# A change to a kernel

A Trainium2 kernel in Tile. Each change is traced through the code before it is run; then its result is given, and at the end why.

## The inputs

From the reference program:

~~~python
D_MODEL = 1024
BATCH = 1
SEQ = 256
DEPTH = 2
GRID_W = 64
CTX_LEN = 256
H_A = 4
DK_A = 128
DV_A = 128
CONV_K = 5
GDN_CHUNK = 64
HQ_B = 8
HKV_B = 2
GROUP_B = HQ_B // HKV_B
DH_B = 64
WINDOW = 128
WIN_BLOCK = 128
ROPE_BASE = 10000.0
H_C = 4
DK_C = 128
DV_C = 128
HGRN_CHUNK = 64
N_GROUPS = 4
EXPERTS_PER_GROUP = 8
N_EXPERTS = N_GROUPS * EXPERTS_PER_GROUP
TOP_K_IN_GROUP = 2
D_EXPERT = 512
MOE_BLOCK = 128
N_BRANCH = 3
DEEPNORM_ALPHA = (2 * DEPTH) ** 0.25
DEEPNORM_BETA = (8 * DEPTH) ** -0.25
LN_EPS = 1e-5
RMS_EPS = 1e-6
L2_EPS = 1e-6
MASK_VALUE = -1e30
F_FLOOR = 1e-30
A_QKV = 2 * H_A * DK_A + H_A * DV_A
IN_SIZES = (A_QKV, 2 * H_A, 2 * H_A, H_A * DV_A,
            HQ_B * DH_B, HKV_B * DH_B, HKV_B * DH_B,
            H_C * DK_C, 2 * H_C * DK_C, H_C * DV_C, H_C * DV_C,
            N_BRANCH * D_MODEL)
D_IN = sum(IN_SIZES)
IN_SPLIT_POINTS = tuple(int(v) for v in np.cumsum(IN_SIZES)[:-1])
F32 = jnp.float32
~~~

The reference program's inputs, by name, type and shape:

~~~text
x: float32 [1, 256, 1024]
c: float32 [1, 1024]
ctx: float32 [1, 256, 1024]
c_ctx: float32 [1024]
w_mod: float32 [2, 1024, 6144]
b_mod: float32 [2, 6144]
w_in: float32 [2, 1024, 8464]
conv_a: float32 [2, 5, 1536]
gdn_a_log: float32 [2, 2, 4]
gdn_dt_bias: float32 [2, 2, 4]
gdn_norm_w: float32 [2, 128]
attn_sink: float32 [2, 8]
hgrn_lb_logits: float32 [2, 2, 512]
hgrn_norm_w: float32 [2, 128]
w_branch_a: float32 [2, 512, 1024]
w_branch_b: float32 [2, 512, 1024]
w_branch_c: float32 [2, 512, 1024]
w_out: float32 [2, 1024, 1024]
ln1_g: float32 [2, 1024]
ln1_b: float32 [2, 1024]
ln2_g: float32 [2, 1024]
ln2_b: float32 [2, 1024]
w_group: float32 [2, 1024, 4]
b_group: float32 [2, 4]
w_router: float32 [2, 1024, 32]
b_router: float32 [2, 32]
w1: float32 [2, 32, 1024, 512]
w3: float32 [2, 32, 1024, 512]
w2: float32 [2, 32, 512, 1024]
~~~

## The kernel

This version passes the check below. Parts that the changes do not touch are left out, as marked.

~~~python
import math
from contextlib import ExitStack
import numpy as np
import concourse.bass as bass
import concourse.tile as tile
from concourse import mybir
from concourse.bass import ds
from concourse._compat import with_exitstack
F32 = mybir.dt.float32
F32R = mybir.dt.float32r
BF16 = mybir.dt.bfloat16
I32 = mybir.dt.int32
AF = mybir.ActivationFunctionType
OP = mybir.AluOpType
AX = mybir.AxisListType
PSUM = bass.MemoryType.PSUM
DRAM = bass.MemoryType.DRAM
P = 128
D = 1024
KD = D // P
T = 512
NB = T // P
CTX = 256
NLAYER = 2
NH = 4
HID = 512
NE = 32
NG = 4
EPG = 8
QKV = 1536
DIN = 8464
C_BETA = 1536
C_GA = 1552
C_BQ, C_BK, C_BV = 2064, 2576, 2704
C_CQ, C_CF, C_CI, C_CG = 2832, 3344, 4368, 4880
C_MG = 5392
ALPHA = (2 * NLAYER) ** 0.25
LN_EPS, RMS_EPS, L2_EPS = 1e-5, 1e-6, 1e-6
ORDER = ((0, 1, 2, 3), (1, 0, 3, 2))
LEVELS = (64, 32, 16, 8, 4, 2, 1)
RB = 64
N_CST = 5
CST_NAMES = ("ident", "ui", "li", "us", "ls")
# ... lines 44 to 48 left out
    lv = [(p // (2 * hb) == f // (2 * hb)) & (p // hb != f // hb) for hb in LEVELS[3:]] + [p == f]
# ... lines 50 to 63 left out
def backbone(ctx: ExitStack, tc: tile.TileContext, a, out, dbg=None, upto=None):
    nc = tc.nc
    dbg = dbg or {}
    def dump(name, src):
        if name in dbg:
            nc.sync.dma_start(dbg[name], src)
    const = ctx.enter_context(tc.tile_pool(name="const", bufs=1))
    wpool = ctx.enter_context(tc.tile_pool(name="wpool", bufs=4))
    dram = ctx.enter_context(tc.tile_pool(name="dscr", bufs=1, space=DRAM))
    psum = ctx.enter_context(tc.tile_pool(name="psum", bufs=1, space=PSUM))
    def ps_tile(shape, tag="mx", name="ps"):
        return psum.tile(shape, F32, tag=tag, name=name, bufs={"pj": 3, "mx": 4, "md": 1}[tag])
    mm = nc.tensor.matmul
    Q = [slice(32 * q, 32 * q + 32) for q in range(4)]
    cst = const.tile([P, N_CST, P], F32, name="cst")
    nc.sync.dma_start(cst, a["cst"])
    ident, ui, li, us, ls = [cst[:, i] for i in range(N_CST)]
    ones = const.tile([P, P], F32, name="ones")
    nc.vector.memset(ones, 1.0)
    X = const.tile([P, NB, D], F32, name="X")
    def transpose(o, i):
        nc.tensor.transpose(o, i, ident[:i.shape[0], :i.shape[0]])
    def rsqrt(pool, y, x, n, tag):
        t = pool.tile([P, n], F32, name="rq_t", tag="sm", bufs=6)
        h = pool.tile([P, n], F32, name="rq_h", tag="sm", bufs=6)
        nc.vector.tensor_scalar(y.bitcast(I32), x.bitcast(I32), 1, None, op0=OP.arith_shift_right)
        nc.vector.tensor_scalar(y.bitcast(I32), y.bitcast(I32), -1.0, float(0x5f3759df), op0=OP.mult, op1=OP.add)
        nc.vector.tensor_scalar(h, x, -0.5, None, op0=OP.mult)
        for _ in range(3):
            nc.vector.tensor_mul(t, y, y)
            nc.vector.tensor_mul(t, t, h)
            nc.vector.scalar_tensor_tensor(y, t, 1.5, y, op0=OP.add, op1=OP.mult)
    def bcast_rows(dst, src_row):
        nc.sync.dma_start(dst, src_row.partition_broadcast(P))
    def load_row(pool, name, src):
        t = pool.tile([P, D], F32, name=name)
        bcast_rows(t, src)
        return t
    def wtile(name="w"):
        return wpool.tile([P, 2048], F32, tag="hl", name=name)
    def rtile(name="raw"):
        return wpool.tile([P, 1024], F32, tag="raw", name=name)
    BOTH = (nc.gpsimd, nc.vector)
    def split_unit(kt, pieces, engines=(nc.gpsimd,)):
# ... lines 108 to 110 left out
        for piece in pieces:
            pn = sum(cn for _, cn in piece)
            rv = rtile()[:, :kt * pn].rearrange("p (k c) -> p k c", k=kt)
            o = 0
            for load, cn in piece:
                load(rv[:, :, o:o + cn])
                o += cn
            nc.scalar.activation(hr[:, :, off:off + pn], rv, AF.Copy)
# ... lines 119 to 122 left out
    def col_load(src, c0, cn):
        return (lambda dst: nc.sync.dma_start(dst, src[:, c0:c0 + cn].rearrange("(k p) c -> p k c", p=P))), cn
    def cols_unit(src, c0, n, kt=KD, engines=(nc.gpsimd,)):
        w = 128
        return split_unit(kt, [[col_load(src, c, min(w, c0 + n - c))] for c in range(c0, c0 + n, w)], engines)
    work = []
    state = {"unit": None}
    def enqueue(name, prepare, computes):
        u = {"name": name, "prepare": prepare, "w": None}
        for i, f in enumerate(computes):
            work.append((u, i == 0, f))
    def prepared(u):
        if u["w"] is None:
            u["w"] = u["prepare"]()
        return u["w"]
    def fill(n=1):
        for _ in range(min(n, len(work))):
            u, first, f = work.pop(0)
            w = prepared(u)
            if first:
                nxt = next((x for x, _, _ in work if x is not u), None)
                if nxt is not None:
                    prepared(nxt)
            f(w)
            bg(2)
    def need(*names):
        while any(u["name"] in names for u, _, _ in work):
            fill()
    def mm3(ps, st, mv, kt):
        for k in range(kt):
            mm(ps, st[0](k), mv[0](k), start=(k == 0), stop=False)
            mm(ps, st[0](k), mv[1](k), start=False, stop=False)
            mm(ps, st[1](k), mv[0](k), start=False, stop=(k == kt - 1))
    modT = [const.tile([P, 6, 2, KD], F32, name=f"modT{i}") for i in range(NLAYER)]
    bmT = [const.tile([P, 6, KD], F32, name=f"bmT{i}") for i in range(NLAYER)]
    mod_d = [{v: dram.tile([2, D], F32, name=f"mod_d{i}_{v}") for v in (2, 5)} for i in range(NLAYER)]
    sT = const.tile([P, KD, 32], F32, name="sT")
    lnT = const.tile([P, 4, NLAYER, KD], F32, name="lnT")
    def mod_prepare():
        with tc.tile_pool(name="modp", bufs=1) as pool:
            r = pool.tile([4 * NLAYER * KD, P], F32, name="lnr")
# ... lines 164 to 168 left out
            r = pool.tile([16, P], F32, name="cr")
            nc.sync.dma_start(r[0:8], a["c_ctx"].rearrange("(k p) -> k p", p=P))
            nc.sync.dma_start(r[8:16], a["c"].rearrange("b (k p) -> (b k) p", p=P))
            th = pool.tile([16, P], F32, name="cth")
# ... lines 173 to 179 left out
            for i in range(NLAYER):
                b = pool.tile([6 * KD, P], F32, name="bm", tag="bm")
# ... lines 182 to 187 left out
    def mod_steps(l, v, ahead=0):
        hold = {}
        def load(k):
            if k < KD and k not in hold:
                hold[k] = rtile("wmod")
                nc.sync.dma_start(hold[k], a["w_mod"][l, k * P:(k + 1) * P, v * D:(v + 1) * D])
        def step(k):
            if k == 0:
                hold["ps"] = ps_tile([P, 256], "md")
            for i in range(ahead + 1):
                load(k + i)
            w = hold[k]
            for j in range(4):
                mm(hold["ps"][32 * j:32 * j + 32, :], sT[:, k, :], w[:, j * 256:(j + 1) * 256],
                   start=(k == 0), stop=(k == KD - 1 and v not in mod_d[l]))
            if k == KD - 1:
                if v in mod_d[l]:
                    bias = rtile("bmod")
                    nc.sync.dma_start(bias[0:1], a["b_mod"][l, v * D:(v + 1) * D].rearrange("(o d) -> o d", o=1))
                    for j in range(4):
                        mm(hold["ps"][32 * j:32 * j + 32, :], ones[0:1, 0:32], bias[0:1, j * 256:(j + 1) * 256],
                           start=False, stop=True)
                finish()
        def finish():
            row = modp.tile([P, 256], F32, name="row", tag="row")
            nc.vector.tensor_copy(row, hold["ps"])
            if v in mod_d[l]:
                for j in range(4):
                    nc.scalar.dma_start(mod_d[l][v][:, j * 256:(j + 1) * 256], row[32 * j:32 * j + 2, :])
                return
            ps = ps_tile([P, 2, P])
            for x in range(2):
                transpose(ps[:, x], row[:, x * P:(x + 1) * P])
            for s in range(2):
                nc.vector.tensor_add(modT[l][:, v, s].rearrange("p (j x) -> p x j", x=2),
                                     ps.rearrange("p x (j m) -> p x j m", m=32)[:, :, :, s],
                                     bmT[l][:, v].rearrange("p (j x) -> p x j", x=2))
        return [lambda k=k: step(k) for k in range(KD)]
    modp = ctx.enter_context(tc.tile_pool(name="modrow", bufs=1))
    background = []
    def bg(n):
        for _ in range(min(n, len(background))):
            background.pop(0)()
    def mod_rows(pool, l, v, streams):
        t = {s: pool.tile([P, D], F32, name=f"mrow{v}_{s}") for s in streams}
        for s in streams:
            bcast_rows(t[s], mod_d[l][v][s])
        return t
    lbD = dram.tile([2, 2, HID], F32, name="lbD")
    def lower_bounds(pool):
        lg = pool.tile([2, 3, HID], F32, name="lg")
        nc.sync.dma_start(lg[:, 0:2], a["hgrn_lb_logits"])
        nc.vector.tensor_max(lg[:, 2], lg[:, 0], lg[:, 1])
        for i in range(2):
            nc.vector.tensor_sub(lg[:, i], lg[:, i], lg[:, 2])
            nc.scalar.activation(lg[:, i], lg[:, i], AF.Exp)
        nc.vector.tensor_add(lg[:, 2], lg[:, 0], lg[:, 1])
        nc.vector.reciprocal(lg[:, 2], lg[:, 2])
        nc.vector.tensor_mul(lg[:, 0], lg[:, 1], lg[:, 2])
        nc.vector.tensor_scalar(lg[:, 1], lg[:, 0], -1.0, 1.0, op0=OP.mult, op1=OP.add)
        nc.scalar.dma_start(lbD.rearrange("x d h -> d x h"), lg[:, 0:2])
    def scale_shift(l, vsh, norm=None):
        sc, sh = modT[l][:, vsh + 1], modT[l][:, vsh]
        if norm is None:
            return sc, sh
        nl, i = norm
        t = const.tile([P, 2, 2, KD], F32, name=f"ss{l}_{vsh}")
        full = [P, 2, KD]
        nc.gpsimd.tensor_mul(t[:, 0], sc, lnT[:, i, nl][:, None, :].to_broadcast(full))
        nc.gpsimd.tensor_mul(t[:, 1], sc, lnT[:, i + 1, nl][:, None, :].to_broadcast(full))
        nc.gpsimd.tensor_add(t[:, 1], t[:, 1], sh)
        return t[:, 0], t[:, 1]
    def x_T(b0, nb, k):
        ps = ps_tile([P, 512])
        for b in range(nb):
            transpose(ps[:, b * P:(b + 1) * P], X[:, b0 + b, k * P:(k + 1) * P])
        return ps[:, :nb * P]
    def normalise(bs):
        n = len(bs)
        mv = const.tile([P, n, 2], F32, name="bmv", tag="bmv", bufs=2)
        ve, r = [const.tile([P, n], F32, name="bve", tag="bve", bufs=4) for _ in range(2)]
        for i, b in enumerate(bs):
            st = const.tile([P, 2, 6], F32, name="bst", tag="bst", bufs=2)
# ... lines 271 to 275 left out
        nm = const.tile([P, n], F32, name="bnm", tag="bve", bufs=4)
# ... lines 277 to 279 left out
    def affine(eng, b, g_row, b_row):
        eng.tensor_mul(X[:, b], X[:, b], g_row)
        eng.tensor_add(X[:, b], X[:, b], b_row)
    mod_prepare()
    for v in (0, 1):
        for f in mod_steps(0, v):
            f()
    for b in range(NB):
        nc.sync.dma_start(X[:, b], a["ctx" if b < 2 else "x"][0, b % 2 * P:(b % 2 + 1) * P])
    for v in range(2, 6):
        background += mod_steps(0, v)
    for l in range(NLAYER):
        need_ctx = l < NLAYER - 1
        q0 = 0 if need_ctx else CTX
        blocks = range(q0 // P, NB)
        nq = T - q0
        yD = [dram.tile([HID, T], F32, name=f"yD{l}_{i}") for i in range(3)]
        gD = dram.tile([HID, T], F32, name=f"gaD{l}")
        cgD = dram.tile([HID, T], F32, name=f"gcD{l}")
        bD = dram.tile([768, T], F32, name=f"bD{l}")
        cqD = dram.tile([HID, T], F32, name=f"cqD{l}")
        cfD = dram.tile([T, 1024], F32, name=f"cfD{l}")
        ciD = dram.tile([T, HID], F32, name=f"ciD{l}")
        mgD = dram.tile([3 * D, T], F32, name=f"mgD{l}")
        aD = [[dram.tile([P, NH * P], F32, name=f"aD{l}_{d}_{c}") for c in range(NB)] for d in range(2)]
        proj = ExitStack()
        hpool = proj.enter_context(tc.tile_pool(name=f"hT{l}", bufs=1))
        stage = proj.enter_context(tc.tile_pool(name=f"stage{l}", bufs=3))
        hTr = hpool.tile([P, 2, KD, T], F32R, name="hT")
        ssc, ssh = scale_shift(l, 0, (l - 1, 2) if l else None)
        for s in range(2):
            for k in range(KD):
                tk = slice(s * CTX, s * CTX + CTX)
                ps = x_T(2 * s, 2, k)
                ht = stage.tile([P, CTX], F32, name="ht", tag="st")
                sc_, sh_ = ssc[:, s, k:k + 1], ssh[:, s, k:k + 1]
                nc.scalar.activation(ht, ps, AF.Identity, bias=sh_, scale=sc_)
                nc.vector.tensor_copy(hTr[:, 0, k, tk], ht)
                (nc.gpsimd if k % 2 else nc.vector).tensor_sub(hTr[:, 1, k, tk], ht, hTr[:, 0, k, tk])
        def proj_T(unit, off, n, t0, ps):
            hr, lr = unit
            mm3(ps, (lambda k: hr[:, k, off:off + n], lambda k: lr[:, k, off:off + n]),
                (lambda k: hTr[:, 0, k, t0:], lambda k: hTr[:, 1, k, t0:]), KD)
        def proj_tok(unit, n, b, ps):
            hr, lr = unit
            tk = slice(b * P, (b + 1) * P)
            mm3(ps, (lambda k: hTr[:, 0, k, tk], lambda k: hTr[:, 1, k, tk]),
                (lambda k: hr[:, k, :n], lambda k: lr[:, k, :n]), KD)
        BULK = BOTH
        def bulk_T(name, col_units, dst, t0, silu=False):
            def compute(unit, off, r0):
                ps = ps_tile([P, T], "pj")
                proj_T(unit, off, P, t0, ps[:, t0:])
                st = stage.tile([P, T], F32, name="st", tag="st")
                if silu:
                    nc.scalar.activation(st[:, t0:], ps[:, t0:], AF.Tanh, scale=0.5)
                    nc.vector.scalar_tensor_tensor(st[:, t0:], st[:, t0:], 1.0, ps[:, t0:], op0=OP.add, op1=OP.mult)
                    nc.sync.dma_start(dst[r0:r0 + P, t0:], st[:, t0:])
                else:
                    nc.scalar.activation(st[:, t0:], ps[:, t0:], AF.Copy)
                    nc.scalar.dma_start(dst[r0:r0 + P, t0:], st[:, t0:])
# ... lines 341 to 344 left out
        def units(c0, n):
            return [[[(c, P)], [(c + P, P)]] for c in range(c0, c0 + n, 256)]
        def bulk_tok(name, c0, n, dst):
            def compute(unit, u, bp):
                ps = ps_tile([P, 512], "pj")
                for b in range(2):
                    proj_tok(unit, 256, bp + b, ps[:, b * 256:(b + 1) * 256])
                st = stage.tile([P, 2, 256], F32, name="st", tag="st")
                nc.scalar.activation(st, ps.rearrange("p (b c) -> p b c", b=2), AF.Copy)
                nc.scalar.dma_start(dst[bp * P:(bp + 2) * P, u:u + 256].rearrange("(b p) c -> p b c", p=P), st)
            for u in range(0, n, 256):
                enqueue(name, lambda u=u: cols_unit(a["w_in"][l], c0 + u, 256, KD, BULK),
                        [lambda w, u=u, bp=bp: compute(w, u, bp) for bp in (0, 2)])
        def enqueue_bulk():
            bulk_T("A2", units(C_GA, HID), gD, q0, silu=True)
            bulk_T("B", [[[(C_BQ + 64 * h, 64), (C_BQ + 256 + 64 * h, 64)] for h in (g, g + 1)] for g in (0, 2)], bD, q0)
            bulk_T("B", units(C_BK, 256), bD[HID:], 0)
            bulk_T("C", units(C_CQ, HID), cqD, q0, silu=True)
            bulk_tok("C", C_CF, 1024, cfD)
            bulk_tok("C", C_CI, HID, ciD)
            bulk_T("C2", units(C_CG, HID), cgD, q0, silu=True)
            bulk_T("M", units(C_MG, 3 * D), mgD, q0)
        A = ExitStack()
        pa = A.enter_context(tc.tile_pool(name=f"A{l}", bufs=1))
        def tmp(shape, name="t", dt=F32):
            return pa.tile(shape, dt, name=name, tag="t", bufs=8)
        kT = pa.tile([P, NH, T], F32, name="kT")
        qT = pa.tile([P, NH, T], F32, name="qT")
        ktok = pa.tile([P, NB, NH, P], F32, name="ktok")
        vn = pa.tile([P, NB, NH, P], F32, name="vn")
        Pm = pa.tile([P, 32, P], F32, name="Pm")
        oaccs = {}
        S = pa.tile([P, 2, NH, P], F32, name="S")
        cw = pa.tile([P, 5, 12], F32, name="cw")
        nwA = pa.tile([P, 1], F32, name="nwA")
        ssk = pa.tile([P, NB, NH], F32, name="ssk")
        ssq = pa.tile([P, NB, NH], F32, name="ssq")
        nrm = pa.tile([P, NB, NH], F32, name="nrm")
        beta = pa.tile([P, 2, NB, NH], F32, name="beta")
        gg = pa.tile([P, 2, NB, NH], F32, name="gg")
        s1 = pa.tile([P, 2, NB, NH], F32, name="s1")
        s2 = pa.tile([P, 2, NB, NH], F32, name="s2")
        e3 = pa.tile([P, 3, 2, NB, NH], F32, name="e3")
        neg = pa.tile([P, 2, NB, NH], F32, name="neg")
# ... lines 389 to 395 left out
        def small_gates(unit):
# ... lines 397 to 407 left out
            al = pa.tile([P, 2, NH], F32, name="al")
            db = pa.tile([P, 2, NH], F32, name="db")
# ... lines 410 to 414 left out
            z, y, s, w, q = [pa.tile(n32, F32, name="sg", tag="sm", bufs=6) for _ in range(5)]
# ... lines 416 to 437 left out
        def key_scalars():
            n16 = [P, NB, NH]
            t = pa.tile(n16, F32, name="kn", tag="sm", bufs=6)
            nc.vector.tensor_scalar(t, ssk, L2_EPS, None, op0=OP.add)
            r = pa.tile(n16, F32, name="kr", tag="sm", bufs=6)
            rsqrt(pa, r.rearrange("p b h -> p (b h)"), t.rearrange("p b h -> p (b h)"), 16, "k")
            nc.vector.tensor_mul(nrm, t, r)
            nc.vector.reciprocal(r, t)
            nc.vector.tensor_mul(s1, beta, r[:, None].to_broadcast([P, 2, NB, NH]))
            nc.vector.tensor_mul(s2, s1, e3[:, 1])
        tails = []
        def flush():
            while tails:
                tails.pop(0)()
        def conv_group(unit, off, j):
# ... lines 453 to 459 left out
            rp = pa.tile([P, 2, CTX + 4], F32, name="rp", tag="rp", bufs=2)
# ... lines 461 to 497 left out
        def conv_unit(j):
            enqueue("A", lambda: cols_unit(a["w_in"][l], j * P, 256, KD, (nc.vector,) if j < 8 else (nc.gpsimd,)),
                    [lambda w: conv_group(w, 0, j), lambda w: conv_group(w, P, j + 1)])
# ... lines 501 to 512 left out
        def uc(d, c, h=0):
            return d * 16 + c * 4 + h
        flush()
        def chunk_decay(d, c):
            G = tmp([P, NH, P])
            for h in range(NH):
                nc.gpsimd.tensor_scalar(G[:, h], (ui, li)[d], gg[:, d, c, h:h + 1], None, op0=OP.mult)
            ps = ps_tile([P, NH, P])
            mm(ps, (ls, us)[d], G, start=True, stop=True)
            E = tmp([P, NH, P])
            nc.scalar.activation(E, ps, AF.Exp)
            return E
        E_next = chunk_decay(0, 0)
        for c in range(NB):
# ... lines 527 to 537 left out
            for d in range(2):
                E = E_next
# ... lines 540 to 553 left out
        def sv(shape, name):
            return pa.tile(shape, F32, name=name, tag="sv", bufs=4)
        FW, BW = slice(0, 16), slice(16, 32)
# ... lines 557 to 580 left out
        w32 = pa.tile([P, 16, 32], F32, name="w32")
# ... lines 582 to 604 left out
        L_, R_ = slice(0, 32), slice(32, 64)
# ... lines 606 to 616 left out
        HA, HB = slice(0, 64), slice(64, 128)
# ... lines 618 to 635 left out
        def finish_a(s):
# ... lines 637 to 640 left out
            sso = pa.tile(n8, F32, name="sso", tag="sm", bufs=6)
# ... lines 642 to 645 left out
            t = pa.tile(n8, F32, name="on", tag="sm", bufs=6)
            nc.vector.tensor_scalar(t, ssq[:, bs], RMS_EPS * P, RMS_EPS * P * L2_EPS, op0=OP.mult, op1=OP.add)
            nc.vector.scalar_tensor_tensor(t, sso, 1.0 / P, t, op0=OP.mult, op1=OP.add)
            r = pa.tile(n8, F32, name="onr", tag="sm", bufs=6)
# ... lines 650 to 662 left out
        def load_at(st):
            cs = [(d, ORDER[d][st]) for d in range(2)]
            t = sv([P, 2, NH, P], "at")
            for d, c in cs:
                if c * P >= q0:
                    nc.sync.dma_start(t[:, d], aD[d][c].rearrange("p (h i) -> p h i", h=NH))
            return t
        at_next = load_at(0)
        for st in range(NB):
# ... lines 672 to 676 left out
            if outp and st // 2 not in oaccs:
                oaccs[st // 2] = pa.tile([P, 2, NH, P], F32, name="oacc", tag="oacc", bufs=1)
            oc = lambda c: oaccs[c // 2][:, c % 2]
            R = [None, None]
# ... lines 681 to 749 left out
        CI = ExitStack()
        pci = CI.enter_context(tc.tile_pool(name=f"CI{l}", bufs=1))
        lf = pci.tile([P, NB, 1024], F32, name="lf")
        kf = pci.tile([P, NB, 1024], F32, name="kf")
        vC = pci.tile([P, NB, NH, P], F32, name="vC")
        B = ExitStack()
        pb = B.enter_context(tc.tile_pool(name=f"B{l}", bufs=1))
        sink = pb.tile([P, 8], F32, name="sink")
        bcast_rows(sink, a["attn_sink"][l])
        vT = pb.tile([P, T], F32, name="vT")
        nc.sync.dma_start(vT, bD[HID + P:HID + 2 * P])
        qk = pb.tile([P, 5, T], F32, name="qk")
        nc.sync.dma_start(qk[:, 0:4, q0:], bD[0:HID, q0:].rearrange("(g p) t -> p g t", p=P))
        nc.sync.dma_start(qk[:, 4], bD[HID:HID + P])
        rope = pb.tile([P, 2, CTX], F32, name="rope")
        nc.sync.dma_start(rope, a["rope"])
        win = pb.tile([P, 2, CTX], F32, name="win")
# ... lines 767 to 789 left out
        def log_gates():
            for h in range(NH):
                for d in range(2):
                    lv = lf[:, :, d * HID + h * P:d * HID + (h + 1) * P]
                    with tc.issue_after(act[-1].ins):
                        act.append(nc.scalar.activation(lv, lv, AF.Ln))
        vtok = pb.tile([P, NB, P], F32, name="vtok")
# ... lines 797 to 800 left out
        rot = pb.tile([P, 5, CTX], F32, name="rot")
# ... lines 802 to 807 left out
        yB = pb.tile([P, 4, T], F32, name="yB")
        act = []
        def scores(qb, g):
# ... lines 811 to 816 left out
            sm = pb.tile([P, 4, 2], F32, name="sm", tag="sm", bufs=4)
            mx, ngm, es, den = [sm[:, i] for i in range(4)]
            p = pb.tile([P, 2, 512], F32, name="p", tag="p", bufs=3)
# ... lines 820 to 826 left out
            def exps():
                for u in range(2):
                    nc.scalar.activation(p[:, u, :n], pss[u][:, :n], AF.Exp, scale=0.125, bias=ngm[:, u:u + 1],
                                         accum_out=den[:, u:u + 1])
                act.append(nc.scalar.activation(es, es, AF.Exp))
# ... lines 832 to 841 left out
        def weights_T(qb, p):
            nk = 2 if qb < 2 else 4
            pT = pb.tile([P, 2, NB, P], F32, name="pT", tag="pT", bufs=2)
            for u in range(2):
                pt = ps_tile([P, NB, P])
                for b in range(nk):
                    transpose(pt[:, b], p[:, u, b * P:(b + 1) * P])
                nc.scalar.activation(pT[:, u, :nk], pt[:, :nk], AF.Copy)
            return pT
        def outputs(qb, g, pT):
            nk = 2 if qb < 2 else 4
            yp = ps_tile([P, P], "pj")
            for b in range(nk):
                for u in range(2):
                    hu = slice(64 * u, 64 * u + 64)
                    mm(yp[hu], vtok[:, b, hu], pT[:, u, b], start=(b == 0), stop=(b == nk - 1))
            nc.vector.tensor_copy(yB[:, g, qb * P:(qb + 1) * P], yp)
# ... lines 859 to 881 left out
        C = ExitStack()
        pc = C.enter_context(tc.tile_pool(name=f"C{l}", bufs=1))
        nwC = pc.tile([P, 1], F32, name="nwC")
        lvm = pc.tile([P, 5, 32], I32, name="lvm")
# ... lines 886 to 888 left out
        def ct(shape, name, bufs=2):
            return pc.tile(shape, F32, name=name, tag=name, bufs=bufs)
        b0 = blocks[0]
        nblk = len(blocks)
        heads = {}
        def head_begin(h):
            H = heads[h] = {}
# ... lines 896 to 918 left out
            el = H["el"] = pc.tile([P, 2, NB], F32, name="el", tag="sm", bufs=6)
# ... lines 920 to 923 left out
        def head_states(h):
            H = heads[h]
# ... lines 926 to 939 left out
        def halves(t, hb):
            return t[:, q0:].rearrange("p (n s w) -> p n s w", s=2, w=hb)
        def level_decays(h, i):
            H = heads[h]
            E = H["E", i] = ct([P, 2, T], "E", 3)
# ... lines 945 to 952 left out
            EL, ER = halves(E[:, 0], hb), halves(E[:, 1], hb)
# ... lines 954 to 958 left out
        def level_products(h, i):
            H = heads[h]
            E = H["E", i]
            hb = (LEVELS + (0,))[i]
            right = H["qc"]
            if hb:
                right = E[:, 1]
                nc.gpsimd.tensor_mul(E[:, 1, q0:], E[:, 1, q0:], H["qc"][:, q0:])
                EL = halves(E[:, 0], hb)
# ... lines 968 to 982 left out
        def level_select(h, i):
            H = heads[h]
# ... lines 985 to 990 left out
            elif i:
                nc.vector.copy_predicated(H["ad"][:, b0:], lvm[:, i - 3][:, None, :].to_broadcast([P, nblk, 32]),
                                          H["near", i][:, b0:])
            if i == len(LEVELS):
                for q in range(4):
                    nc.gpsimd.tensor_copy(H["at"][Q[q], b0:, Q[q]], H["ad"][Q[q], b0:])
        def head_out(h):
            H = heads[h]
            po = H["po"] = ps_tile([P, NB, P])
            for c in blocks:
                tk = slice(c * P, (c + 1) * P)
                adds = [(H["qd"][:, d, tk], H["Sc"][:, d, ORDER[d].index(c) - 1])
                        for d in range(2) if ORDER[d].index(c)]
                mm(po[:, c], H["at"][:, c], vC[:, c, h], start=True, stop=not adds)
                for i, (x, y) in enumerate(adds):
                    mm(po[:, c], x, y, start=False, stop=(i == len(adds) - 1))
            sm = pc.tile([P, NB], F32, name="smc", tag="sm", bufs=6)
            yn = H["yn"] = ct([P, NB, P], "es")
            for c in blocks:
                nc.scalar.activation(yn[:, c], po[:, c], AF.Square, accum_out=sm[:, c:c + 1])
            nc.vector.tensor_scalar(sm[:, b0:], sm[:, b0:], 1.0 / P, 4.0 * RMS_EPS, op0=OP.mult, op1=OP.add)
            r = pc.tile([P, NB], F32, name="rc", tag="sm", bufs=6)
            rsqrt(pc, r[:, b0:], sm[:, b0:], nblk, "c")
            for c in blocks:
                nc.vector.tensor_scalar(yn[:, c], po[:, c], r[:, c:c + 1], None, op0=OP.mult)
        def head_store(h):
            H = heads.pop(h)
            ps = ps_tile([P, NB, P])
            for c in blocks:
                transpose(ps[:, c], H["yn"][:, c])
            nc.vector.scalar_tensor_tensor(H["gt"][:, q0:], ps.rearrange("p b t -> p (b t)")[:, q0:], nwC,
                                           H["gt"][:, q0:], op0=OP.mult, op1=OP.mult)
            nc.scalar.dma_start(yD[2][h * P:(h + 1) * P, q0:], H["gt"][:, q0:])
# ... lines 1024 to 1051 left out
        if upto == "C":
            dump(f"yC{l}", yD[2])
            proj.close()
            return
        streams = (0, 1) if need_ctx else (1,)
        M = ExitStack()
        pm = M.enter_context(tc.tile_pool(name=f"M{l}", bufs=1, side="right"))
        mgr = pm.tile([P, 2, KD, nq], F32R, name="mg")
# ... lines 1060 to 1063 left out
        Y_ = ExitStack()
        py = Y_.enter_context(tc.tile_pool(name=f"Y{l}", bufs=1, side="right"))
        ys_ = []
        for br in range(3):
            yr = py.tile([P, 2, NH, nq], F32R, name=f"y{br}")
            for g in range(0, NH, 2):
                y = py.tile([P, 2, nq], F32, name="y", tag="y", bufs=1)
# ... lines 1071 to 1074 left out
        def branch_unit(br, u):
            w = a["w_branch_" + "abc"[br]][l]
            if br != 1:
                return cols_unit(w, u * 256, 256, 4, BOTH)
            def load(c0):
                def f(dst):
                    for half in range(2):
                        nc.sync.dma_start(dst[64 * half:64 * half + 64],
                                          w[256 * half:256 * half + 256, c0:c0 + P].rearrange("(g p) c -> p g c", p=64))
                return f
            return split_unit(4, [[(load(c), P)] for c in (u * 256, u * 256 + P)], BOTH)
        acc = {}
        def branch_compute(w, br, u, o):
            hr, lr = w
            cg = 2 * u + o
            if br == 0:
                acc[cg] = py.tile([P, nq], F32, name="acc", tag="acc", bufs=4)
# ... lines 1092 to 1094 left out
            gt = pm.tile([P, nq], F32, name="gt", tag="gt", bufs=3)
# ... lines 1096 to 1115 left out
        need("M")
        bg(len(background))
        proj.close()
        dump(f"Y{l}", None)
        need("Y")
        Y_.close()
        Z_ = ExitStack()
        pz = Z_.enter_context(tc.tile_pool(name=f"Z{l}", bufs=1, side="right"))
        g1 = mod_rows(pz, l, 2, streams)
        if need_ctx:
            lower_bounds(pz)
        W_ = ExitStack()
        pw = W_.enter_context(tc.tile_pool(name=f"pw{l}", bufs=1))
        wr = pw.tile([P, KD, NG + NE], F32, name="wr")
        nc.sync.dma_start(wr[:, :, 0:NG], a["w_group"][l].rearrange("(k p) c -> p k c", p=P))
        nc.sync.dma_start(wr[:, :, NG:], a["w_router"][l].rearrange("(k p) c -> p k c", p=P))
        br_ = pw.tile([P, NG + NE], F32, name="br_")
        bcast_rows(br_[:, 0:NG], a["b_group"][l])
        bcast_rows(br_[:, NG:], a["b_router"][l])
        QT = 256
        ns = 2 * nq
        nqt = ns // QT
        nxs = 0
        NEW = 6 if need_ctx else 9
        ew = W_.enter_context(tc.tile_pool(name=f"ew{l}", bufs=NEW))
# ... lines 1141 to 1155 left out
        def load_piece(slot):
            i = queue[0]
            if i >= 6 * NE:
                return
            queue[0] += 1
            pieces[i] = fetch(i // 6, i % 6, slot())
            slots[i] = slot
        def reload(e):
            for i in range(6 * e, 6 * e + 6):
                if i in slots:
                    load_piece(slots[i])
        ew_slot = lambda: [ew.tile([P, 2048], F32, name="we", tag="w")]
        hl_slot = lambda: [wtile("we")]
        raw_slot = lambda: [rtile("we") for _ in range(2)]
        def out_compute(w, u, bp):
            hr, lr = w
            cs = slice(u * 256, (u + 1) * 256)
            ps = ps_tile([P, 2, 256], "pj")
            for i in range(2):
                tk = slice((bp + i) * P - q0, (bp + i + 1) * P - q0)
                mm3(ps[:, i], (lambda k: mgr[:, 0, k, tk], lambda k: mgr[:, 1, k, tk]),
                    (lambda k: hr[:, k], lambda k: lr[:, k]), KD)
            t = pz.tile([P, 2, 256], F32, name="ot", tag="ot", bufs=3)
            nc.vector.scalar_tensor_tensor(t, ps, 0.5, g1[bp // 2][:, cs][:, None, :].to_broadcast([P, 2, 256]),
                                           op0=OP.mult, op1=OP.mult)
            nc.vector.scalar_tensor_tensor(X[:, bp:bp + 2, cs], X[:, bp:bp + 2, cs], ALPHA, t,
# ... lines 1182 to 1190 left out
        for _ in range(4):
            load_piece(hl_slot)
        if not need_ctx:
            for _ in range(2):
                load_piece(raw_slot)
        if need_ctx:
            background.extend(mod_steps(l + 1, 0, 2) + mod_steps(l + 1, 1, 2))
# ... lines 1198 to 1205 left out
        nb = nt // P
        b0 = q0 // P
        E_ = ExitStack()
        pe = E_.enter_context(tc.tile_pool(name=f"E{l}", bufs=1, side="right"))
        XS = pe.tile([P, KD, ns + RB], F32, name="XS")
# ... lines 1211 to 1215 left out
        wgt = pe.tile([P, 2, nb], F32, name="wgt")
        pos = pe.tile([P, 2, nb], F32, name="pos")
        posi = pe.tile([P, 2, nb], I32, name="posi")
        cnt_i = pe.tile([1, 2, NE], I32, name="cnt_i")
        def block_pool(stack, bufs):
            return stack.enter_context(tc.tile_pool(name=f"px{l}_{bufs}", bufs=bufs, side="right"))
        px = block_pool(E_, 2) if nqt <= 2 else None
        R_ = ExitStack()
        pr = R_.enter_context(tc.tile_pool(name=f"R{l}", bufs=1, side="right"))
        io = pr.tile([P, QT], F32, name="io")
        nc.gpsimd.iota(io, pattern=[[1, QT]], base=0, channel_multiplier=0, allow_small_or_imprecise_dtypes=True)
        qoff = pr.tile([P, nqt], F32, name="qoff")
        nc.gpsimd.iota(qoff, pattern=[[QT, nqt]], base=0, channel_multiplier=0, allow_small_or_imprecise_dtypes=True)
        rk = pr.tile([P, NE], F32, name="rk")
        nc.gpsimd.tensor_scalar(rk, io[:, :NE], -1.0, 100.0, op0=OP.mult, op1=OP.add)
        b16 = pr.tile([P, 2, P], BF16, name="b16")
        nc.gpsimd.tensor_copy(b16[:, 0], us)
# ... lines 1233 to 1235 left out
        def half_tile(dt, name):
            return pr.tile([P, nt], dt, name=name, tag="h", bufs=2 * KD)
        h2T = [half_tile(F32, "h2T") for _ in range(KD)]
        lg = pr.tile([P, nb, NG + NE], F32, name="lg")
        for s in streams:
            for k in range(KD):
                tk = slice(s * CTX - q0, s * CTX - q0 + CTX)
                nc.scalar.activation(h2T[k][:, tk], x_T(2 * s, 2, k), AF.Identity, bias=ssh[:, s, k:k + 1],
                                     scale=ssc[:, s, k:k + 1])
            lgp = ps_tile([P, 2, NG + NE])
            for i in range(2):
                b = 2 * s - b0 + i
                for k in range(KD):
                    mm(lgp[:, i], h2T[k][:, b * P:(b + 1) * P], wr[:, k], start=(k == 0), stop=(k == KD - 1))
            nc.vector.tensor_add(lg[:, 2 * s - b0:2 * s - b0 + 2], lgp,
                                 br_[:, None, :].to_broadcast([P, 2, NG + NE]))
            bg(4)
        h2r = []
        for k in range(KD):
            ps = ps_tile([P, nb, P])
            for b in range(nb):
                transpose(ps[:, b], h2T[k][:, b * P:(b + 1) * P])
            hi, lo = [half_tile(F32R, x).rearrange("p (b c) -> p b c", b=nb) for x in ("h2hi", "h2lo")]
            nc.scalar.activation(hi, ps, AF.Copy)
            nc.vector.tensor_sub(lo, ps, hi)
            h2r.append((hi, lo))
        def first_max(vals, n, oh, m):
            shp = [P, nb, n]
            eq = pr.tile(shp, F32, name="eq", tag="eq", bufs=2)
            mx = pr.tile([P, nb], F32, name="mxi", tag="sm", bufs=8)
            nc.vector.tensor_reduce(m, vals, axis=AX.X, op=OP.max)
            nc.vector.tensor_tensor(eq, vals, m[:, :, None].to_broadcast(shp), OP.is_equal)
            nc.vector.tensor_mul(eq, eq, rk[:, None, :n].to_broadcast(shp))
            nc.vector.tensor_reduce(mx, eq, axis=AX.X, op=OP.max)
            nc.vector.tensor_tensor(oh, eq, mx[:, :, None].to_broadcast(shp), OP.is_equal)
        def sml(name):
            return pr.tile([P, nb], F32, name=name, tag="sm", bufs=8)
        ohg = pr.tile([P, nb, NG], F32, name="ohg")
        gm, gw, m1, m2 = [pr.tile([P, nb], F32, name=n) for n in ("gm", "gw", "m1", "m2")]
        first_max(lg[:, :, 0:NG], NG, ohg, gm)
        s4 = [P, nb, NG, EPG]
        ml = pr.tile([P, nb, NE], F32, name="ml")
        ml4 = ml.rearrange("p b (g e) -> p b g e", g=NG)
        pen = pr.tile([P, nb, NG], F32, name="pen")
        nc.vector.tensor_scalar(pen, ohg, 1.0, 1e30, op0=OP.subtract, op1=OP.mult)
        nc.vector.tensor_mul(ml4, lg[:, :, NG:].rearrange("p b (g e) -> p b g e", g=NG),
                             ohg[:, :, :, None].to_broadcast(s4))
        nc.vector.tensor_add(ml4, ml4, pen[:, :, :, None].to_broadcast(s4))
        oh = [pr.tile([P, nb, NE], F32, name=f"oh{i}") for i in range(2)]
        first_max(ml, NE, oh[0], m1)
        nc.vector.scalar_tensor_tensor(ml, oh[0], -3e30, ml, op0=OP.mult, op1=OP.add)
        first_max(ml, NE, oh[1], m2)
        asg = pr.tile([P, nb, NE], BF16, name="asg")
        nc.vector.tensor_add(asg, oh[0], oh[1])
        prk = ps_tile([P, nb, NE])
        for b in range(nb):
            for bb in range(b):
                mm(prk[:, b], b16[:, 1], asg[:, bb], start=(bb == 0), stop=False)
            mm(prk[:, b], b16[:, 0], asg[:, b], start=(b == 0), stop=True)
        pct = ps_tile([P, 2, NE])
        for b in range(nb):
            mm(pct[:, 0], b16[:, 1], asg[:, b], start=(b == 0), stop=(b == nb - 1))
        pcc = ps_tile([NE, 1])
        for b in range(nb):
            mm(pcc, asg[:, b], b16[:, 1, 0:1], start=(b == 0), stop=(b == nb - 1))
        ccol = pr.tile([NE, P], F32, name="ccol")
        nc.vector.tensor_copy(ccol, pcc.to_broadcast([NE, P]))
        mm(pct[:, 1], ccol, us[:NE, :NE], start=True, stop=True)
        cs_ = pr.tile([P, 2, NE], F32, name="cs_")
        nc.vector.tensor_copy(cs_, pct)
        nc.vector.tensor_copy(cnt_i, cs_[0:1])
        pall = pr.tile([P, nb, NE], F32, name="pall")
        nc.vector.tensor_add(pall, prk, cs_[:, 1][:, None, :].to_broadcast([P, nb, NE]))
        for i in range(2):
            nc.vector.tensor_mul(oh[i], oh[i], pall)
            nc.vector.tensor_reduce(pos[:, i], oh[i], axis=AX.X, op=OP.add)
        nc.vector.tensor_copy(posi, pos)
        bg(4)
        posq = pr.tile([P, 2, nb, nqt], F32, name="posq")
        nc.vector.tensor_sub(posq, pos[:, :, :, None].to_broadcast([P, 2, nb, nqt]),
                             qoff[:, None, None, :].to_broadcast([P, 2, nb, nqt]))
        def permute(q):
            on = pr.tile([P, nb, QT], F32R, name="on", tag="on", bufs=2)
            for b in range(nb):
                o1 = pr.tile([P, QT], F32, name="o1", tag="o1", bufs=2)
                nc.vector.tensor_scalar(o1, io, posq[:, 0, b, q:q + 1], None, op0=OP.is_equal)
                nc.vector.scalar_tensor_tensor(on[:, b], io, posq[:, 1, b, q:q + 1], o1, op0=OP.is_equal, op1=OP.add)
            for kp in range(0, KD, 2):
                ps = ps_tile([P, 2, QT], "pj")
                for i in range(2):
                    for b in range(nb):
                        for x in range(2):
                            mm(ps[:, i], h2r[kp + i][x][:, b], on[:, b], start=(b == 0 and x == 0),
                               stop=(b == nb - 1 and x == 1))
                sl = slice(q * QT, (q + 1) * QT)
                if kp % 4:
                    nc.vector.tensor_copy(XS[:, kp:kp + 2, sl], ps)
# ... lines 1333 to 1339 left out
        eg = pr.tile([P, nb, NG], F32, name="eg")
        nc.vector.tensor_sub(eg, lg[:, :, 0:NG], gm[:, :, None].to_broadcast([P, nb, NG]))
        nc.scalar.activation(eg, eg, AF.Exp)
        nc.vector.tensor_reduce(gw, eg, axis=AX.X, op=OP.add)
# ... lines 1344 to 1351 left out
        WHY = "a slot is counted once, so start and count stay within the slots"
        ysD = dram.tile([ns + RB, D], F32, name=f"ysD{l}")
# ... lines 1354 to 1356 left out
        def expert_block(px, e, off, piece=None, rb=RB):
# ... lines 1358 to 1361 left out
            nj = HID // P // ng
            grp = [slice(g * rb, (g + 1) * rb) for g in range(ng)]
            if isinstance(off, int):
                xt = XS[:, :, off:off + rb]
            else:
                xt = px.tile([P, KD, RB], F32, name="xt")[:, :, :rb]
                nc.vector.tensor_copy(xt, XS[:, :, ds(off, rb)])
            ph = ps_tile([P, 2, nj * P])
            for i, w in enumerate((w1, w3)):
                for k in range(KD):
                    for g in range(ng):
                        mm(ph[grp[g], i], xt[:, k], w(k, g * nj * P, nj * P),
                           start=(k == 0), stop=(k == KD - 1), tile_position=(0, g * rb))
            hd = px.tile([P, 256], F32, name="hd")[:, :nj * P]
            nc.scalar.activation(hd, ph[:, 0], AF.Silu)
# ... lines 1377 to 1380 left out
            hh = px.tile([P, 2, P], F32, name="hh")[:, :nj]
# ... lines 1382 to 1384 left out
            for f in range(ng):
                for j in range(nj):
                    k = nj * f + j
                    for g in range(ng):
                        mm(py[grp[g]], hh[:, j, grp[f]], w2(k, g * nd, nd), start=(k == 0), stop=(k == 3),
                           tile_position=(0, g * rb))
            yo = px.tile([P, 512], F32, name="yo")[:, :nd]
            nc.scalar.activation(yo, py, AF.Copy)
            nc.gpsimd.dma_start(ysD[ds(off, rb)].rearrange("s (g c) -> g s c", g=ng), yo)
        def counted(i, e, top):
            return nc.values_load(cnt_i[0:1, i, e:e + 1], min_val=0, max_val=top, skip_runtime_bounds_check_because=WHY)
        def more(i):
            return nc.s_assert_within(i, 0, ns, skip_runtime_bounds_check_because=WHY)
# ... lines 1398 to 1405 left out
        reload(0)
        bg(4)
        for q in range(1, nqt):
            permute(q)
        bg(len(background))
        dump(f"XS{l}", XS)
        R_.close()
        NE2 = 3
        ew2 = E_.enter_context(tc.tile_pool(name=f"ew2{l}", bufs=NE2, side="right"))
        px = px or block_pool(E_, 2)
        ew2_slot = lambda: [ew2.tile([P, 2048], F32, name="we", tag="w")]
        def streamed(e):
            t = ew2_slot()
            last = [None, None]
            def piece(j):
                if last[0] != j:
                    last[:] = [j, fetch(e, j, t)]
                return last[1]
            return piece
# ... lines 1425 to 1428 left out
        for _ in range(NE2):
            load_piece(ew2_slot)
        for e in range(1, NE):
            cnt, off = counted(0, e, nt), counted(1, e, ns)
            with tc.If(cnt > RB // 2) as large:
# ... lines 1434 to 1444 left out
        F_ = ExitStack()
        pf = F_.enter_context(tc.tile_pool(name=f"F{l}", bufs=1))
        g2 = mod_rows(pf, l, 5, streams)
        yg = {}
        for b in range(nb):
            for i in range(2):
                t = yg[b, i] = pf.tile([P, D], F32, name="yg", tag="yg", bufs=2 * nb)
# ... lines 1452 to 1471 left out
INPUTS = ["x", "c", "ctx", "c_ctx", "w_mod", "b_mod", "w_in", "conv_a", "gdn_a_log", "gdn_dt_bias", "gdn_norm_w",
          "attn_sink", "hgrn_lb_logits", "hgrn_norm_w", "w_branch_a", "w_branch_b", "w_branch_c", "w_out",
          "ln1_g", "ln1_b", "ln2_g", "ln2_b", "w_group", "b_group", "w_router", "b_router", "w1", "w3", "w2"]
def kernel(**inputs):
# ... lines 1476 to 1480 left out
    aps = {k.split("_", 1)[1]: nc.dram_tensor(k, v.shape, mybir.dt.from_np(v.dtype), kind="ExternalInput").ap()
           for k, v in arrays.items()}
    out = nc.dram_tensor("out_0", (1, 256, D), F32, kind="ExternalOutput").ap()
# ... lines 1484 to 1488 left out
~~~

## The check

Each version is built for the chip and then run in the instruction-level simulator with its race detector on. The run must end, and the outputs must be finite and agree with the reference within bounds. A version can fail by a data race, a semaphore race, a deadlock, NaN or inf, wrong values, a read of memory that it has not written, or a refusal by the build. The simulator fills memory that was never written with NaN and refuses most reads of bytes that still belong to an earlier tile. Tile gives a tile its slot at its first write; tiles of one tag take their slots in the order in which the code first writes them, while other ready work may be reordered; a deadlock over slots is found when the kernel is built.

## Change 1, to the kernel above

~~~diff
--- before.py
+++ after.py
@@ -1126,7 +1126,9 @@
             lower_bounds(pz)
         W_ = ExitStack()
         pw = W_.enter_context(tc.tile_pool(name=f"pw{l}", bufs=1))
-        wr = pw.tile([P, KD, NG + NE], F32, name="wr")
+        wr_ = pw.tile([P, (KD - 1) * (NG + NE) + 64], F32, name="wr")
+        nc.gpsimd.memset(wr_[:, KD * (NG + NE):], 0.0)
+        wr = wr_[:, :KD * (NG + NE)].rearrange("p (k c) -> p k c", k=KD)
         nc.sync.dma_start(wr[:, :, 0:NG], a["w_group"][l].rearrange("(k p) c -> p k c", p=P))
         nc.sync.dma_start(wr[:, :, NG:], a["w_router"][l].rearrange("(k p) c -> p k c", p=P))
         br_ = pw.tile([P, NG + NE], F32, name="br_")
@@ -1242,13 +1244,20 @@
                 tk = slice(s * CTX - q0, s * CTX - q0 + CTX)
                 nc.scalar.activation(h2T[k][:, tk], x_T(2 * s, 2, k), AF.Identity, bias=ssh[:, s, k:k + 1],
                                      scale=ssc[:, s, k:k + 1])
-            lgp = ps_tile([P, 2, NG + NE])
+            lT = ps_tile([P, CTX])
+            tk = slice(s * CTX - q0, s * CTX - q0 + CTX)
+            for k in range(KD):
+                mm(lT[64 * (k % 2):64 * (k % 2) + 64], wr_[:, k * (NG + NE):k * (NG + NE) + 64], h2T[k][:, tk],
+                   start=(k < 2), stop=(k >= KD - 2),
+                   tile_position=(0, 64 * (k % 2)))
+            ls_ = pr.tile([P, CTX], F32, name="ls", tag="o1", bufs=2)
+            nc.vector.tensor_copy(ls_, lT)
+            lgp = ps_tile([P, 2, 2, 64])
             for i in range(2):
-                b = 2 * s - b0 + i
-                for k in range(KD):
-                    mm(lgp[:, i], h2T[k][:, b * P:(b + 1) * P], wr[:, k], start=(k == 0), stop=(k == KD - 1))
-            nc.vector.tensor_add(lg[:, 2 * s - b0:2 * s - b0 + 2], lgp,
-                                 br_[:, None, :].to_broadcast([P, 2, NG + NE]))
+                transpose(lgp[:, i].rearrange("p x c -> p (x c)"), ls_[:, i * P:(i + 1) * P])
+            lv = lg[:, 2 * s - b0:2 * s - b0 + 2]
+            nc.vector.tensor_add(lv, lgp[:, :, 0, :NG + NE], br_[:, None, :].to_broadcast([P, 2, NG + NE]))
+            nc.vector.tensor_add(lv, lv, lgp[:, :, 1, :NG + NE])
             bg(4)
         h2r = []
         for k in range(KD):
@@ -1304,13 +1313,12 @@
         cs_ = pr.tile([P, 2, NE], F32, name="cs_")
         nc.vector.tensor_copy(cs_, pct)
         nc.vector.tensor_copy(cnt_i, cs_[0:1])
-        pall = pr.tile([P, nb, NE], F32, name="pall")
+        pall = pr.tile([P, nb, NE], F32, name="pall", tag="eq", bufs=2)
         nc.vector.tensor_add(pall, prk, cs_[:, 1][:, None, :].to_broadcast([P, nb, NE]))
         for i in range(2):
             nc.vector.tensor_mul(oh[i], oh[i], pall)
             nc.vector.tensor_reduce(pos[:, i], oh[i], axis=AX.X, op=OP.add)
         nc.vector.tensor_copy(posi, pos)
-        bg(4)
         posq = pr.tile([P, 2, nb, nqt], F32, name="posq")
         nc.vector.tensor_sub(posq, pos[:, :, :, None].to_broadcast([P, 2, nb, nqt]),
                              qoff[:, None, None, :].to_broadcast([P, 2, nb, nqt]))
~~~

### Trace

1. Hunks in order.
 - Hunk 1: `wr` becomes a view of a new flat tile `wr_` in pool `pw`, of (KD-1)*(NG+NE)+64 = 7*36+64 = 316 floats. A gpsimd memset covers the columns from 288 on. The two DMAs are unchanged.
 - Hunk 2: the router logits are computed transposed into a new PSUM tile `lT` (tag "mx", [128, 256]). They are copied to the SBUF tile `ls_` (tag "o1") and transposed into `lgp` ([P, 2, 2, 64], tag "mx"). Two adds then write `lg`.
 - Hunk 3: `pall` moves onto tag "eq" with bufs=2, and one `bg(4)` disappears.

2. Coverage of `wr_`. `wr_[:, :288].rearrange("p (k c) -> p k c", k=KD)` gives k = 8, c = 36. DMA one writes c 0..3 and DMA two writes c 4..35 of each k, so columns 0..287 are written. The memset writes 288..315. The reads are `wr_[:, k * (NG + NE):k * (NG + NE) + 64]`: k=0 reads 0..63, k=3 reads 108..171, k=7 reads 252..315, which ends exactly at the tile's end. No byte is read unwritten. Columns 36..63 of each window are the next k's weights, or zeros for k=7, so they give finite junk in output rows 36..63 of each half. The tracker orders each matmul after the memset and DMAs whose columns it reads. The memset is an SBUF write by GpSimd, which is legal.

3. Shapes and array placement. The stationary operand is [128, 64], the moving operand `h2T[k][:, tk]` is [128, 256], and the output is `lT[64 * (k % 2):... + 64]`, [64, 256]. For even k, output partitions 0..63 go with `tile_position=(0, 0)`; for odd k, 64..127 go with (0, 64). The Trainium skill's tensor-engine page ties the column tile to the output's start partition at 0/32/64/96, which holds here. All operands are F32. For layer 1, q0 = 256 and s = 1 give tk = 0..255. For layer 0, s = 0 gives 0..255 and s = 1 gives 256..511. Both fit nt.

4. Do two open groups in one bank destroy each other? `lT` is 1 KiB per partition, so it lies in one bank. k=0 has start=True and clears quadrants 0 and 1. k=1 has start=True and clears quadrants 2 and 3 while the first group is open. k=2..7 have start=False, alternating halves; stop is set at k=6 and k=7. The Trainium skill's PSUM page says the zero region is the bank times the quadrants written, and groups in different quadrants are independent. Even k accumulate in 0..63 and odd k in 64..127, as intended. Both are column tiles with row position 0, so the row-tile collision does not arise.

5. The evacuation. `nc.vector.tensor_copy(ls_, lT)` reads all 128 partitions by 256 columns, all written by step 4. It depends on every matmul into `lT`, the last at k=7. `ls_` is [P, 256] F32, the same size as `o1` ([P, QT], QT = 256), so tag "o1" does not grow.

6. Can tag "o1" jam? In layer 0 the first writes are `ls_` for s=0, `ls_` for s=1, then the `o1` tiles of `permute(0)`. Each `ls_` is last read by its two transposes, which need nothing from `permute`. So the slots free before the first `o1` must be written, and the order stays acyclic. In layer 1 only one `ls_` exists.

7. The transposes. For i=0, `ls_[:, 0:128]` is [128, 128] and its output is `lgp[:, 0]` flattened to [128, 128]; for i=1, columns 128..255 go to `lgp[:, 1]`. The x and c dims are contiguous, so the flatten is legal. `lgp` is 2*2*64*4 = 1 KiB, one bank. The second transpose clears bits but not data, and nothing accumulates there. After transposition, row p is token i*128+p, column c with x=0 is the even-k sum and x=1 the odd-k sum. Junk columns 36..63 are finite and sliced off.

8. The adds. `nc.vector.tensor_add(lv, lgp[:, :, 0, :NG + NE], br_...)` has one PSUM and one SBUF input, shape [P, 2, 36] on both. `nc.vector.tensor_add(lv, lv, lgp[:, :, 1, :NG + NE])` again has one PSUM input. The limit of one PSUM tensor input is respected. `lv` covers blocks 2s-b0 and 2s-b0+1: layer 0 gives 0,1 and 2,3; layer 1 (b0 = 2, s = 1) gives 0,1. `lg` is fully written. The same eight products are summed in two halves with the bias added between, all in fp32, so only rounding changes. A changed expert choice would need a tie within that rounding.

9. Names. `ls_` does not overwrite `ls`, which `chunk_decay` in layer 1 still needs. `tk` is set again inside the loop to the value its readers expect. `lv` in `log_gates` is that function's own local, so the new `lv` does not disturb it. `wr` keeps its [P, 8, 36] shape for any later reader.

10. PSUM slots: can tag "mx" with four slots deadlock? In first-write order, the eight `x_T` tiles of a stream come first, each released by its activation. Then `lT` is released by the copy, and `lgp` by the second add. Each tile's release depends only on earlier tiles, and at most `lT` and `lgp` are involved at once. The `finish()` tiles from `bg` come after the adds. No cycle appears.

11. `pall` on tag "eq". Three `first_max` calls take slots 0, 1, 0 in turn; `pall` is the fourth tile. Its predecessor, the second `eq`, was last read when `oh[0]` was written. `pall` is written after `prk` and `cs_`, when that reader has long been able to finish. The live contents are not shared: `oh[i]`, `prk` and `cs_` are separate tiles. Its size [P, nb, NE] equals the largest `eq`. No printed later `eq` is taken while `pall` is needed.

12. The removed `bg(4)`. In layer 0 the printed extension adds `mod_steps(l + 1, 0, 2) + mod_steps(l + 1, 1, 2)`, 16 steps; lines 1198 to 1205 are left out. The loop pops 4 and 4; the later `bg(4)` after `reload(0)` pops 4, and `bg(len(background))` before `R_.close()` takes whatever is left. So `modT[1]` is written before `scale_shift(1, 0, ...)`. Do delayed `wmod` loads get stuck behind `reload(0)`? In layer 0 the printed preload uses `hl_slot`, while `raw_slot` is used only under `if not need_ctx`. The mod step holds at most three of four "raw" slots. The expert's pieces do not depend on the background steps. The queue drains.

13. Space. `wr_` is 1264 bytes against 1152, a growth of 112 bytes, with padding 128. `pall` leaves its own 512 bytes in layer 0 and 256 in layer 1. While `R_` is open the sum shrinks. After `R_` closes, the growth of 128 bytes remains with `ew2`; that total cannot be formed from the printed lines.

14. Weighing. No ordering, coverage, slot or legality fault follows from the printed code. The riskiest new access is the 64-wide overlapping weight window at k=7; `nc.gpsimd.memset(wr_[:, KD * (NG + NE):], 0.0)` closes it. Next is the pair of open groups in `lT`, closed by their separate quadrants and `start=(k < 2)`. Residual risk lies in unseen space totals and in rounding near a routing tie. The version is expected to pass.

Verdict before the run: it passes the check (chance of passing: 86 in 100).

### Result

The version passed the check.

## Why change 1 passed

A near version failed with a data race:

~~~text
PsumBankConflict: PSUM bank conflict (core 0): PE WRITE(ps_7686) and the earlier PE WRITE(ps_7686) both use PSUM bank 1, partitions 0-31, and nothing orders them: the earlier instruction is PE instruction #4196 and engine PE is only synchronized with PE instructions through #4195. PSUM collision: two Tensor Engine matmuls from different row tiles (stationary operands at SBUF partitions 0 and 64, tiling mode 64x128) write the same PSUM bank quadrant (partitions 0-127 and 0-127) without ordering. The PE array runs different row tiles of one tiling mode concurrently; on trn2 this is NRT error 1004 (PSUM_COLLISION) at 4 or more fp32 columns per matmul and silently wrong sums at 1-2 columns.
[cut]
~~~

From that version to this one (the hunks that bear on the fault; 5 others are left out):

~~~diff
--- before.py
+++ after.py
@@ -1129,5 +1127,7 @@
         W_ = ExitStack()
         pw = W_.enter_context(tc.tile_pool(name=f"pw{l}", bufs=1))
-        wr = pw.tile([P, KD, NG + NE], F32, name="wr")
+        wr_ = pw.tile([P, (KD - 1) * (NG + NE) + 64], F32, name="wr")
+        nc.gpsimd.memset(wr_[:, KD * (NG + NE):], 0.0)
+        wr = wr_[:, :KD * (NG + NE)].rearrange("p (k c) -> p k c", k=KD)
         nc.sync.dma_start(wr[:, :, 0:NG], a["w_group"][l].rearrange("(k p) c -> p k c", p=P))
         nc.sync.dma_start(wr[:, :, NG:], a["w_router"][l].rearrange("(k p) c -> p k c", p=P))
@@ -1249,15 +1248,12 @@
             tk = slice(s * CTX - q0, s * CTX - q0 + CTX)
             for k in range(KD):
-                mm(lT[64 * (k % 2):64 * (k % 2) + NG + NE], wr[:, k], h2T[k][:, tk], start=(k < 2), stop=(k >= KD - 2),
+                mm(lT[64 * (k % 2):64 * (k % 2) + 64], wr_[:, k * (NG + NE):k * (NG + NE) + 64], h2T[k][:, tk],
+                   start=(k < 2), stop=(k >= KD - 2),
                    tile_position=(0, 64 * (k % 2)))
             ls_ = pr.tile([P, CTX], F32, name="ls", tag="o1", bufs=2)
-            for x in range(2):
-                xs = slice(64 * x, 64 * x + NG + NE)
-                nc.vector.tensor_copy(ls_[xs], lT[xs])
+            nc.vector.tensor_copy(ls_, lT)
             lgp = ps_tile([P, 2, 2, 64])
             for i in range(2):
-                for x in range(2):
-                    xs = slice(64 * x, 64 * x + NG + NE)
-                    nc.tensor.transpose(lgp[:, i, x, :NG + NE], ls_[xs, i * P:(i + 1) * P], ident[xs, xs])
+                transpose(lgp[:, i].rearrange("p x c -> p (x c)"), ls_[:, i * P:(i + 1) * P])
             lv = lg[:, 2 * s - b0:2 * s - b0 + 2]
             nc.vector.tensor_add(lv, lgp[:, :, 0, :NG + NE], br_[:, None, :].to_broadcast([P, 2, NG + NE]))
~~~

The weak place is the step that turns the split logits back to token rows. Two half-sums sit in `lT` at partitions 0..63 and 64..127. The near version transposed each half on its own, `nc.tensor.transpose(lgp[:, i, x, :NG + NE], ls_[xs, i * P:(i + 1) * P], ident[xs, xs])`, so stationary operands started at SBUF partitions 0 and 64. These are different row tiles writing one bank, `lgp`. The message names exactly that: "tiling mode 64x128", bank 1, both writes to `ps_7686`.

The rule comes from the message and from the Trainium skill's PSUM page: different row tiles of one tiling mode may not write the same PSUM bank quadrant at the same time, and software must order them.

This version issues `transpose(lgp[:, i].rearrange("p x c -> p (x c)"), ls_[:, i * P:(i + 1) * P])`: one full 128-row operand, hence no second row tile. The copy `nc.vector.tensor_copy(ls_, lT)` needs all 128 rows of `lT` written. The 64-column window `wr_[:, k * (NG + NE):k * (NG + NE) + 64]` fills rows 36..63 of each half, and `nc.gpsimd.memset(wr_[:, KD * (NG + NE):], 0.0)` covers columns 288..315, which only k=7 reads past the weights. The split matmuls themselves stay at row position 0, in separate quadrants.

The trace in hindsight. The forecast was right. Step 7 decided it by its [128, 128] operand, with step 2 closing the padding. The trace raised row tiles only in step 4, for the `lT` matmuls; it never asked the question of the transposes, where the near version failed, so that closure is implicit. Recounted: 7*36+64 = 316 columns, k=7 reads 252..315, growth 112 bytes, `pall` 512 and 256 bytes, 16 background steps. Step 12 leans on left-out lines for the expert's pieces, and step 13 could not form the space total; the pass settles both for the build and the simulator, as well as step 8's rounding doubt for this input. Chip behaviour is not run.

To carry over. When a matmul is split into column halves and its result transposed back, check that transposes of one tiling mode do not start at different SBUF partitions while writing the same PSUM bank quadrant without ordering, and that a copy of the whole PSUM tile finds every row written.
